# A change to a kernel

A Trainium2 kernel in raw Bass. Each change is traced through the code before it is run; then its result is given, and at the end why.

## The inputs

From the reference program:

~~~python
D_MODEL = 1024
BATCH = 1
SEQ = 256
DEPTH = 2
N_MIXERS = 2
N_A = (DEPTH + 1) // 2
N_B = DEPTH // 2
EPS = 1e-6
A_HEADS = 4
A_DQK = D_MODEL // 8
A_DV = D_MODEL // 4
A_CHUNK = 64
A_TOK = 2 * A_HEADS * A_DQK + 2 * A_HEADS * A_DV + 2 * A_HEADS
B_HEADS = 16
B_KV_HEADS = 2
B_GROUP = B_HEADS // B_KV_HEADS
B_HD = D_MODEL // 16
B_WINDOW = 128
B_BLOCK = 128
B_TOK = (B_HEADS + 2 * B_KV_HEADS) * B_HD
ROT_DIM = B_HD // 4
ROPE_THETA = 500000.0
N_MEM = 256
M_HEADS = 4
M_HD = D_MODEL // 8
M_Q = M_HEADS * M_HD
A_IN = A_TOK + M_Q
B_IN = B_TOK + M_Q
A_OUT = A_HEADS * A_DV + M_Q
B_OUT = B_HEADS * B_HD + M_Q
D_FF = 256 * ((8 * D_MODEL // 3 + 255) // 256)
HEAD_DIM = 64
BLOCK_Q = 128
NORM_EPS = 1e-6
MLA_HEADS = 8
MLA_Q_RANK = 256
MLA_KV_RANK = 128
MLA_NOPE = 64
MLA_ROPE = 32
MLA_V = 64
ROPE_BASE = 10000.0
DIFF_HEADS = 4
DIFF_QK = 64
DIFF_V = 2 * DIFF_QK
DIL_CONFIGS = ((128, 1), (512, 4), (2048, 16))
DIL_GROUPS = len(DIL_CONFIGS)
DIL_HEADS_PER_GROUP = 4
def setup_inputs(seed=0):
    out = dict(first_inputs(seed))
    for name, value in second_inputs(seed + 1).items():
        if name != "x":
            out[name + "_2"] = value
    return out
def setup_inputs(seed=0):
    import zlib
    import numpy as np
    out = dict(_drawn_inputs(seed))
    spreads = {}
    factors = {'mem_norm_g': 7.283,
     'xa_q_norm_g': 8.0,
     'xa_k_norm_g': 8.0,
     'a_h_norm_g': 2.908,
     'b_q_norm_g': 8.0,
     'b_k_norm_g': 8.0,
     'b_sinks': 38.272,
     'ev_cq_g_2': 5.752,
     'ev_ckv_g_2': 3.177,
     'ev_lam_k2_2': 34.456,
     'ffn_conv_b_2': 5.046,
     'ev_lam_q1_2': 8.0,
     'ev_lam_k1_2': 8.0,
     'ev_subln_g_2': 8.0,
     'ev_post_g_2': 3.341,
     'od_pre_g_2': 3.13,
     'od_post_g_2': 3.967,
     'ffn_post_g_2': 2.774}
    for name, (base, spread) in spreads.items():
        noise = np.random.default_rng([zlib.crc32(name.encode()), seed]).standard_normal(out[name].shape)
        drawn = base * np.exp(spread * noise) if base else spread * noise
        out[name] = __import__('jax').numpy.asarray(drawn.astype(out[name].dtype))
    for name, factor in factors.items():
        out[name] = (out[name] * factor).astype(out[name].dtype)
    return out
~~~

## The kernel

This version passes the check below. Parts that the changes do not touch are left out, as marked.

~~~python
from contextlib import ExitStack
import numpy as np
import concourse.bass as bass
from concourse import mybir
F32 = mybir.dt.float32
F32R = mybir.dt.float32r
I32 = mybir.dt.int32
ALU = mybir.AluOpType
ACT = mybir.ActivationFunctionType
AX = mybir.AxisListType.X
P = 128
D = 1024
T = 256
# ... lines 14 to 17 left out
BANK = 512
# ... lines 19 to 29 left out
OUT_TILES = {12: 1, 8: 1, 4: 2}
# ... lines 31 to 60 left out
        last = c.dve.tensor_tensor(c.wlo[:, slot, s], c.wraw[:, raw, s], c.whi[:, slot, s].bitcast(F32), ALU.subtract)
# ... lines 62 to 116 left out
        for _ in range(run - laps * RAW):
# ... lines 118 to 122 left out
        last = pe.matmul(out, a, b, start=start and i == 0, stop=stop and i == 2, skip_group_check=skip)
# ... lines 124 to 126 left out
    pe.matmul(bank, w_hi, x_both, start=k == 0, stop=False)
# ... lines 128 to 131 left out
def first_products_pe(c, cnt, banks, u, ready, late, groups=None, operands=None):
# ... lines 133 to 144 left out
        for g, (first, n) in enumerate(groups or ()):
# ... lines 146 to 150 left out
def feature_sums_pe(c, sq, first, counted=None):
# ... lines 152 to 159 left out
        last = c.pe.matmul(c.ps_sum[:, P:T], c.mean_d[:, :], v[:, P:T], start=False, stop=True).then_inc(c.sum_done, 1)
    return last
def busy_pe(c, n):
    for _ in range(n):
# ... lines 164 to 201 left out
    for g, (first, n) in enumerate(groups):
# ... lines 203 to 218 left out
def post_norm_dve(c, cnt, kind, gain, half=False):
# ... lines 220 to 225 left out
        first, n = groups[g]
        return v[:, first:first + n, :]
    def scaled(g):
        both = c.inv[:, :].unsqueeze(1).to_broadcast([P, groups[g][1], T])
# ... lines 230 to 234 left out
        first, n = groups[g]
# ... lines 236 to 267 left out
    act_step(c, cnt, c.act.activation(dst, src, ACT.Ln, bias=c.eps[:, 0:1]))
    return c.act.activation(dst, dst, ACT.Exp, scale=-0.5)
def inverse_act(c, cnt):
    c.act.wait_ge(c.sum_done, cnt.norm + 1)
    inverse_root_act(c, cnt, c.inv[:, :], c.ps_sum[:, 0:T]).then_inc(c.inv_ready, 1)
# ... lines 273 to 281 left out
def normed_dve(c, cnt, src, gain):
    for k in range(KD + 1):
        if k < KD:
            c.dve.scalar_tensor_tensor(c.xn[:, k, :], src[:, k, :], c.gains[:, gain + k:gain + k + 1],
                                       c.inv[:, :], ALU.mult, ALU.mult).then_inc(c.xn_ready, 1)
# ... lines 287 to 305 left out
def ffn_pe(c, cnt, name, wide):
    pe, u0, g0 = c.pe, FIRST_UNIT[name], cnt.out
    late = name in LATE_SCALED
    per = 2 if wide else 1
    def up(j, turn):
# ... lines 311 to 313 left out
        if g >= 4:
            pe.wait_ge(c.bank_free, g + per - 4 + step * per)
        banks = [c.ps_gemm[:, g % 4 + i, :] for i in range(per)]
# ... lines 317 to 327 left out
        last.then_inc(c.unit_done, 1)
# ... lines 329 to 339 left out
    for n in range(KD):
        pe.wait_ge(c.bank_free, g0 + n - 3)
        bank = c.ps_gemm[:, (g0 + n) % 4, :]
        for half in range(2):
# ... lines 344 to 351 left out
            last.then_inc(c.unit_done, 1)
    cnt.out = g0 + KD
    cnt.xn += KD
    cnt.ffn += 1
def hidden_slice(turn, j, rest):
    at = 2 * j * T + rest * T
# ... lines 358 to 361 left out
def ffn_act(c, cnt, name, conv, after, ahead):
    act, u0, g0 = c.act, FIRST_UNIT[name], cnt.out
# ... lines 364 to 377 left out
    def rounded(j, turn, step):
        act.wait_ge(c.hid_ready, NF * cnt.ffn + j + 1 + step)
        act.activation(c.h_flat[:, hidden_slice(turn, j, 0)], c.hid[:, j % 2, :], ACT.Copy).then_inc(c.hid_hi_ready, 1)
    def hidden(j, turn):
# ... lines 382 to 385 left out
        act.wait_ge(c.unit_done, u0 + j + 1 + step)
# ... lines 387 to 391 left out
        else:
            for side in range(2):
                act.activation(c.cv[:, j % 2, side, :], c.ps_gemm[:, (g0 + j) % 4, side * T:(side + 1) * T], ACT.Identity,
                               bias=tap(c, conv, j, side, 3, turn),
# ... lines 396 to 410 left out
    u0, g0 = u0 + NF, g0 + (NF if conv is not None else 2 * NF)
# ... lines 412 to 425 left out
    cnt.out = g0 + KD
    cnt.sq += KD
    cnt.split = min(u0 + 2 * KD + 1, c.units)
# ... lines 429 to 432 left out
def ffn_dve(c, cnt, name, conv, src, gain, ahead, post):
    dve, u0, g0 = c.dve, FIRST_UNIT[name], cnt.out
# ... lines 435 to 455 left out
        bank = c.ps_gemm[:, (g0 + j) % 4, :]
# ... lines 457 to 468 left out
    def summed(j, turn):
# ... lines 470 to 480 left out
        if late:
            dve.tensor_tensor(v, v, c.inv[:, :].unsqueeze(1).to_broadcast([P, 2, T]), ALU.mult).then_inc(c.scaled_ready, 1)
# ... lines 483 to 497 left out
    u0, g0 = u0 + NF, g0 + (NF if conv is not None else 2 * NF)
    for n in range(KD):
# ... lines 500 to 503 left out
        dve.wait_ge(c.unit_done, u0 + 2 * n + 2)
        bank = c.ps_gemm[:, (g0 + n) % 4, :]
# ... lines 506 to 528 left out
    cnt.out = g0 + KD
    cnt.sq += KD
    cnt.split = min(u0 + 2 * KD + 1, c.units)
# ... lines 532 to 557 left out
def dve_step(c, cnt, ins):
    cnt.step += 1
    ins.then_inc(c.dve_steps, 1)
    c.dve.wait_ge(c.dve_steps, cnt.step)
def next_bank(c, cnt):
    if cnt.out >= 4:
        c.pe.wait_ge(c.bank_free, cnt.out - 3)
    cnt.out += 1
    return c.ps_gemm[:, (cnt.out - 1) % 4, :]
def bank_of(c, g):
    return c.ps_gemm[:, g % 4, :]
def feature_tiles_pe(c, cnt, u, tiles, ks, x_hi, x_lo, ready=None, done=True, late=False, groups=None):
# ... lines 570 to 582 left out
    if done:
        last.then_inc(c.unit_done, 1)
def token_unit_pe(c, u, banks, width, ks, per, part, x_hi, x_lo, first_block=0, tts=(0, 1)):
# ... lines 586 to 593 left out
    if tts[-1]:
        last.then_inc(c.unit_done, 1)
def token_tiles_pe(c, cnt, u, units, width, ks, x_hi, x_lo, first_block=0):
    banks = [next_bank(c, cnt), next_bank(c, cnt)]
    for i in range(units):
        token_unit_pe(c, u + i, banks, width, ks, ks // units, i, x_hi, x_lo, first_block)
def split_for(split, c, cnt, u):
    split_below(split, c, cnt, u + 1 + SPLIT)
def take(c, cnt, u, dst, src_cols, scale=None, tt=None):
    split_for(split_lo, c, cnt, u)
    c.dve.wait_ge(c.unit_done, u + 1)
    src = bank_of(c, cnt.out)[:, src_cols] if not isinstance(src_cols, tuple) else src_cols[0](bank_of(c, cnt.out))
    if tt is not None:
        ins = c.dve.tensor_scalar(dst, src, c.inv_col[:, tt:tt + 1], None, ALU.mult)
    else:
        both = c.inv[:, :].unsqueeze(1).to_broadcast([P, 2, T])
        dst, src = (v.rearrange("p (k t) -> p k t", t=T) for v in (dst, src))
        if scale is None:
            ins = c.dve.tensor_tensor(dst, src, both, ALU.mult)
        else:
            ins = c.dve.scalar_tensor_tensor(dst, src, scale, both, ALU.mult, ALU.mult)
    ins.then_inc(c.bank_free, 1)
    cnt.out += 1
def copy_out(c, cnt, u, dst):
    split_for(split_lo, c, cnt, u)
    c.dve.wait_ge(c.unit_done, u + 1)
    c.dve.tensor_copy(dst, bank_of(c, cnt.out)).then_inc(c.bank_free, 1)
# ... lines 621 to 624 left out
        last = c.pe.transpose(c.ps_t[:, tt:tt + 1], c.inv[0:1, tt * P:(tt + 1) * P], c.ident[0:1, 0:1])
# ... lines 626 to 638 left out
def head_inverse_act(c, cnt, width):
# ... lines 640 to 642 left out
    inverse_root_act(c, cnt, c.hinv[:, 0:width], c.ps_sum[:, 0:width]).then_inc(c.hn_inv, 1)
    cnt.hi += 1
def head_sum_pe(c, cnt, mean, width, parts=1):
# ... lines 646 to 649 left out
    for i in range(parts):
        last = c.pe.matmul(c.ps_sum[:, 0:width], mean[:, :], c.hsq[:, i * width:(i + 1) * width],
# ... lines 652 to 654 left out
def head_inverse_dve(c, cnt):
    cnt.hn += 1
# ... lines 657 to 664 stand in the diff
        self.kept = self.cols // 2 if differ else self.cols
        self.blocks = self.kept // P
        self.groups = -(-self.blocks // 4)
def prob_block(c, job, slot, b):
    return c.ss[:, slot, b * P:(b + 1) * P]
# ... lines 670 to 685 stand in the diff
def turn_pe(c, cnt, job, n, g, two=0):
    c.pe.wait_ge(c.probs_ready, n + 1)
    c.pe.wait_ge(c.turned_taken, cnt.turn - 1 if two else cnt.turn)
    bank = turn_bank(c, cnt, two)
    for b in range(4 * g, min(4 * g + 4, job.blocks)):
        last = c.pe.transpose(bank[:, b % 4 * P:(b % 4 + 1) * P], prob_block(c, job, n % 3, b), c.ident[:, :])
    last.then_inc(c.turned, 1)
    cnt.turn += 1
def values_pe(c, cnt, job, bank):
    c.pe.wait_ge(c.turned_taken, cnt.turn)
    for view, terms in job.values:
        for a, (v, b) in enumerate(terms):
            last = c.pe.matmul(view(bank), v, c.pt[:, b * P:(b + 1) * P], start=a == 0, stop=a == len(terms) - 1)
    last.then_inc(c.values_done, 1)
def exps_act(c, job, n, bank):
    c.act.wait_ge(c.max_ready, n + 1)
    if n >= 3:
        c.act.wait_ge(c.values_done, n - 2)
    s, w = n % 3, job.width
# ... lines 705 to 711 stand in the diff
def turned_act(c, cnt, job, n, g, two=0):
    if n and g == 0:
# ... lines 714 to 718 left out
def outputs_act(c, cnt, job, n, bank):
    if job.raw is not None:
        return
    rows, y0, tiles, tok = job.y
    c.act.wait_ge(c.values_done, n + 1)
    src = bank[rows, 0:tiles * P].rearrange("p (n t) -> p n t", t=P)
    c.act.activation(c.y_hi[rows, y0:y0 + tiles, tok:tok + P], src, ACT.Copy).then_inc(c.y_hi_ready, 1)
    cnt.yh += 1
def maxima_dve(c, cnt, job, n, bank):
# ... lines 728 to 734 stand in the diff
        dve_step(c, cnt, dve.tensor_tensor(nm, nm, job.rows[2], ALU.min))
        dve.tensor_tensor(sd, job.sink, nm, ALU.add).then_inc(c.max_ready, 1)
    else:
        dve.tensor_scalar(nm, m, -job.scale, None, ALU.mult).then_inc(c.max_ready, 1)
def rounded_act_copy(c, twin, v):
# ... lines 740 to 746 stand in the diff
    den, sd = (c.small[:, s, a:a + h] for a in (32, 48))
    v3 = c.ss[:, s, 0:job.cols].rearrange("p (h w) -> p h w", w=w)
# ... lines 749 to 757 left out
        first, second = c.ss[:, s, 0:job.kept], c.ss[:, s, job.kept:job.cols]
        ins = dve.tensor_tensor(first, first, second, ALU.add)
    ins.then_inc(c.probs_ready, 1)
def outputs_dve(c, cnt, job, n, bank):
    if job.raw is None:
        rows, y0, tiles, tok = job.y
# ... lines 764 to 769 left out
    else:
        c.dve.wait_ge(c.values_done, n + 1)
        dst, tiles = job.raw
        c.dve.tensor_copy(dst, bank[:, 0:tiles * P].rearrange("p (n t) -> p n t", t=P)).then_inc(c.values_taken, 1)
# ... lines 774 to 781 left out
def attention_pe(c, cnt, jobs, after=None):
# ... lines 783 to 785 left out
    for i, job in enumerate(jobs):
# ... lines 787 to 799 left out
def attention_act(c, cnt, jobs, after=None, between=None, first=0):
# ... lines 801 to 804 left out
    for i, job in enumerate(jobs):
# ... lines 806 to 814 left out
def attention_dve(c, cnt, jobs, after=None, between=None, first=0):
# ... lines 816 to 823 left out
    for i, job in enumerate(jobs):
# ... lines 825 to 833 left out
def memory_jobs(c):
    jobs = []
    for tt in range(2):
        t = slice(tt * P, (tt + 1) * P)
        scores = [(h * T, T, [(c.mq[:, h, t], c.mem_k[:, h, :])]) for h in range(4)]
        values = [(lambda bank, h=h: bank[:, h * P:(h + 1) * P],
# ... lines 840 to 842 left out
def pair(v, i):
    return v[:, 2 * i:2 * i + 2, :].rearrange("p h t -> p (h t)")
# ... lines 845 to 855 left out
def project_pe(c, cnt, u0, ks, y_ready, first=0):
    c.pe.wait_ge(*y_ready)
    per = OUT_TILES[ks]
    for i in range(first, KD // per):
        feature_tiles_pe(c, cnt, u0 + i, per, ks, c.y_hi, c.y_lo)
def project_act(c, cnt, u0, ks, src, ahead=False):
    per = OUT_TILES[ks]
    wide = min(per, 2)
    for n in range(0, KD, wide):
        u = u0 + n // per
        split_below(split_hi, c, cnt, u + 3 if u < u0 + (KD - 1) // per else u + 2)
        bank = bank_of(c, cnt.out)
        cnt.out += 1
        for k in range(n, n + wide):
            if src is c.x:
                c.act.wait_ge(c.bank_free, cnt.out)
            else:
                c.act.wait_ge(c.unit_done, u + 1)
# ... lines 874 to 884 left out
def project_dve(c, cnt, u0, ks, post=None, ahead=None):
    per = OUT_TILES[ks]
    wide = min(per, 2)
    for n in range(0, KD, wide):
        u = u0 + n // per
        last = u0 + (KD - 1) // per
# ... lines 891 to 893 left out
        c.dve.wait_ge(c.unit_done, u + 1)
        bank = bank_of(c, cnt.out)[:, 0:wide * T]
# ... lines 896 to 922 left out
def memory_pe(c, cnt):
    bank = next_bank(c, cnt)
# ... lines 925 to 931 left out
    last.then_inc(c.unit_done, 1)
# ... lines 933 to 936 left out
    banks = [next_bank(c, cnt), next_bank(c, cnt)]
# ... lines 938 to 941 left out
def early_hi_act(c, cnt, dst, src, gain, first=None):
    for k in range(KD):
# ... lines 944 to 948 left out
        c.act.activation(dst[:, k, :], src[:, k, :], ACT.Identity, scale=c.gains[:, gain + k:gain + k + 1]).then_inc(c.xhi_ready, 1)
    cnt.xn += KD
    cnt.unscaled += KD
def early_lo_dve(c, cnt, dst, src, hi, gain, first=None):
# ... lines 953 to 977 left out
def memory_dve(c, cnt, gain, x_gain):
# ... lines 979 to 994 left out
    c.dve.wait_ge(c.unit_done, 4)
    for mt in range(2):
        c.dve.tensor_scalar(c.mem_v[:, mt, :], bank_of(c, cnt.out), c.inv_col[:, mt:mt + 1], None, ALU.mult).then_inc(c.bank_free, 1)
# ... lines 998 to 1008 left out
def mix_a_pe(c, cnt, a):
    pe, u0 = c.pe, FIRST_UNIT["mix_a"]
# ... lines 1011 to 1018 left out
    for side in range(2):
# ... lines 1020 to 1024 left out
    jobs, n, banks = memory_jobs(c), cnt.job, []
# ... lines 1026 to 1058 left out
        for i, row in enumerate((a.g, a.fm)):
# ... lines 1060 to 1064 left out
        last = pe.matmul(c.ps_s[:, h * T:(h + 1) * T], c.one_row[0:4, h, :], a.neg_m[0:4, :], start=True, stop=True)
# ... lines 1066 to 1072 left out
    for side in range(2):
# ... lines 1074 to 1081 left out
        last = pe.matmul(c.ps_s[:, h * P:(h + 1) * P], a.k[:, h, P:T], a.q[:, h, P:T], start=True, stop=True)
    last.then_inc(c.a_dots_done, 1)
    ring = cnt.out
    for _ in range(2):
# ... lines 1086 to 1098 left out
    for _ in range(2):
# ... lines 1100 to 1115 left out
    for t in range(2):
        out_part(t, parts[t], range(4, 8)).then_inc(c.unit_done, 1)
    project_pe(c, cnt, u0 + 14, 12, (c.a_y_split, 4), 2)
def mix_a_act(c, cnt, a):
    act, u0 = c.act, FIRST_UNIT["mix_a"]
    inverse_act(c, cnt)
    act.dma_start(a.norm_gain, c.dram["a_norm"].to_broadcast([P, D])).then_inc(c.a_gain_in, 16)
    g0 = cnt.out
# ... lines 1124 to 1135 left out
    jobs, n, ring = memory_jobs(c), cnt.job, cnt.out + 6
# ... lines 1137 to 1194 left out
def mix_a_dve(c, cnt, a, gain):
    dve, u0 = c.dve, FIRST_UNIT["mix_a"]
    inverse_dve(c, cnt)
    for i in range(6):
        dst, scale = ((c.mq, None), (a.q, P ** -0.5), (a.k, None))[i // 2]
# ... lines 1200 to 1209 left out
    bank = bank_of(c, cnt.out)
# ... lines 1211 to 1227 left out
    jobs, n = memory_jobs(c), cnt.job
    def values(chunk):
# ... lines 1230 to 1256 left out
        last = dve.tensor_scalar(a.w0[:, h, :], c.ps_s[:, h * T:(h + 1) * T], a.g_col[:, h:h + 1], 0.0, ALU.add, ALU.min)
    for h in range(A_HEADS):
        last = dve.tensor_scalar(a.w1[:, h, :], c.ps_s[:, h * T + P:(h + 1) * T], a.g_col[:, 4 + h:5 + h], 0.0,
                                 ALU.add, ALU.min)
# ... lines 1261 to 1322 left out
B_HD = 64
# ... lines 1324 to 1329 left out
    room, rows = Space(c.room), Space(c.spare[12, "hi"], c.spare[12, "lo"])
# ... lines 1331 to 1340 left out
    b.row, b.neg_row = room.take(2 * 16), room.take(2 * 16)
# ... lines 1342 to 1353 left out
def window_jobs(c, b):
    jobs = []
    for chunk in range(2):
        for blk, pairs, i0 in ((0, 4, 4 * chunk), (1, 2, 4 * chunk), (1, 2, 4 * chunk + 2)):
# ... lines 1358 to 1371 left out
            jobs.append(Job(2 * pairs, w, None, bias, scores, values, (slice(0, P), i0, pairs, blk * P),
                            sink=by_half(b.sinks[:, heads]), rows=(columns_, by_half(neg_row), by_half(b.neg_sinks[:, heads])),
                            needs=(c.b_turned_taken, 2 + 2 * chunk + blk)))
# ... lines 1375 to 1385 left out
        last = c.pe.transpose(bank[:, j * P:(j + 1) * P], src, c.ident[:, :])
# ... lines 1387 to 1397 left out
def mix_b_pe(c, cnt, b):
    pe, u0, g0 = c.pe, FIRST_UNIT["mix_b"], cnt.out
# ... lines 1400 to 1403 left out
    jobs, windows, n, banks = memory_jobs(c), window_jobs(c, b), cnt.job, []
    keys = c.ps_gemm[:, 2, :]
# ... lines 1406 to 1454 left out
def mix_b_act(c, cnt, b):
    act, u0 = c.act, FIRST_UNIT["mix_b"]
    inverse_act(c, cnt)
    for dst, src in ((b.gain, c.dram["b_gain"].to_broadcast([P, 2 * B_HD])), (b.mask, c.dram["b_mask"]),
                     (b.sinks, c.dram["b_sinks"].to_broadcast([P, 16])), (b.freq, c.dram["b_freq"].to_broadcast([P, B_ROT])),
                     (b.pos_raw, c.dram["positions"])):
        act.dma_start(dst, src).then_inc(c.b_in, 16)
    g0 = cnt.out
    jobs, windows, n = memory_jobs(c), window_jobs(c, b), cnt.job
# ... lines 1464 to 1473 left out
        first, heads = ((16, 2), (0, 8), (8, 8))[step]
# ... lines 1475 to 1488 left out
        act.activation(v, v, ACT.Exp, scale=-0.5).then_inc(c.b_roots_out, 1)
    keys = c.ps_gemm[:, 2, :]
# ... lines 1491 to 1537 left out
def mix_b_dve(c, cnt, b, gain):
    dve, u0, g0 = c.dve, FIRST_UNIT["mix_b"], cnt.out
    inverse_dve(c, cnt)
    jobs, windows, n = memory_jobs(c), window_jobs(c, b), cnt.job
# ... lines 1542 to 1548 left out
        for dst, v, table in ((r[0], x1, 0), (r[1], x2, 1), (r[2], x2, 2), (r[3], x1, 3)):
# ... lines 1550 to 1554 left out
    def sums(step):
        heads = (2, 8, 8)[step]
        v = b.k_row if step == 0 else b.row[:, 16 * (step - 1):16 * step]
        dve.wait_ge(c.b_squares_ready, step + 1)
        dve.tensor_reduce(v, b.sq[:, 0:2 * heads * B_HD].rearrange("p (h d) -> p h d", d=B_HD), AX, ALU.add).then_inc(c.b_roots_in, 1)
# ... lines 1560 to 1574 left out
    for part in TWO_PI_PARTS:
# ... lines 1576 to 1592 left out
    for table, angle, half in ((0, b.cos, 0), (1, b.sin, 1), (2, b.cos, 1), (3, b.sin, 0)):
        g = q_gain[:, half * B_ROT:(half + 1) * B_ROT].unsqueeze(1).to_broadcast([P, 2, B_ROT])
        last = dve.tensor_tensor(b.tables[table].rearrange("p (s d) -> p s d", s=2), angle.rearrange("p (s d) -> p s d", s=2), g, ALU.mult)
    dve_step(c, cnt, last)
    dve.wait_ge(c.unit_done, u0 + 3)
    for tt in range(2):
        bank, inv = bank_of(c, cnt.out), c.inv_col[:, tt:tt + 1]
# ... lines 1600 to 1602 left out
        dve.tensor_scalar(b.v[:, tt, :], bank[:, P:2 * P], inv, None, ALU.mult).then_inc(c.bank_free, 1)
# ... lines 1604 to 1633 left out
def exact_parts(value, bits, n):
    out = []
    for _ in range(n - 1):
        m, e = np.frexp(value)
        part = np.round(m * 2 ** bits) / 2 ** bits * 2.0 ** e
# ... lines 1639 to 1674 left out
    e.lam, e.pair, e.dots = s.take(4), s.take(2), s.take(2)
    return e
def latent_jobs(c, e):
    jobs = []
    for blk, heads in ((0, 8), (1, 4)):
# ... lines 1680 to 1682 left out
        bias = banked_bias(c, lambda h, n: mask, heads, w)
        for h0 in range(0, 8, heads):
            place = {h: h % 2 * (heads // 2) + (h - h0) // 2 for h in range(h0, h0 + heads)}
            scores = [(place[h] * w, w, [(e.qr[:, h // 4, q], e.kr[:, h % 4, 0:w])]) for h in place]
# ... lines 1687 to 1690 left out
            values = [(lambda bank, a=h % 2 * B_HD, b=(h - h0) // 2 * P: bank[a:a + B_HD, b:b + P],
# ... lines 1692 to 1695 left out
def differential_jobs(c, e):
    jobs = []
    for blk, heads in ((0, 4), (1, 2)):
        w = P * (blk + 1)
        q = slice(blk * P, (blk + 1) * P)
        for h0 in range(0, 4, heads):
            table = e.alibi_r.rearrange("p (h r t) -> p h r t", r=2, t=T)
            bias = banked_bias(c, lambda h, n: table[:, h0:h0 + n, h // n, T - w:T], 2 * heads, w)
            halves = [slice(r * B_HD, (r + 1) * B_HD) for r in range(2)]
            scores = [((r * heads + h - h0) * w, w, [(e.dq[halves[r], h, q], e.dk[halves[r], h, 0:w])])
                      for h in range(h0, h0 + heads) for r in range(2)]
            values = [(lambda bank, b=(h - h0) * P: bank[:, b:b + P],
# ... lines 1708 to 1712 left out
def mix_e_pe(c, cnt, e):
    pe, u0 = c.pe, FIRST_UNIT["mix_e"]
# ... lines 1715 to 1723 left out
    jobs = differential_jobs(c, e) + latent_jobs(c, e)
    banks = [next_bank(c, cnt), next_bank(c, cnt)]
# ... lines 1726 to 1728 left out
    pe.matmul(c.ps_sum[:, 0:2], c.ones[0:64, :], e.pair[0:64, :], start=True, stop=True).then_inc(c.e_lambda_dots, 1)
    pe.wait_ge(c.bank_free, cnt.out - 2)
    pe.wait_ge(c.exp_ready, cnt.job)
    pe.wait_ge(c.rounded, 4)
# ... lines 1733 to 1750 left out
def zero_keys(c, name, buffers):
    c.pool.wait_ge(c.inv_ready, NORMS.index(name) + 1)
    for buf in buffers:
        c.pool.memset(buf, 0.0).then_inc(c.zeroed, 1)
def mix_e_act(c, cnt, e):
    act, u0 = c.act, FIRST_UNIT["mix_e"]
    inverse_act(c, cnt)
    for dst, name in ((e.cos, "e_cos"), (e.sin, "e_sin"), (e.mask, "e_mask"), (e.alibi, "e_alibi"),
                      (e.lam[0:64, :], "e_lam")):
        act.dma_start(dst, c.dram[name]).then_inc(c.e_tables_in, 16)
    g0 = cnt.out
# ... lines 1762 to 1779 left out
    jobs = differential_jobs(c, e) + latent_jobs(c, e)
    act.wait_ge(c.e_lambda_dots, 1)
    act.activation(e.dots, c.ps_sum[:, 0:2], ACT.Exp).then_inc(c.e_lambda_exp, 1)
# ... lines 1783 to 1786 left out
    first = cnt.job
# ... lines 1788 to 1799 left out
def mix_e_dve(c, cnt, e, gain):
    dve, u0 = c.dve, FIRST_UNIT["mix_e"]
    inverse_dve(c, cnt)
    def copies(u, pieces, late=True):
        split_below(split_lo, c, cnt, min(u + 3, u0 + 11))
        dve.wait_ge(c.unit_done, u + 1)
        bank = bank_of(c, cnt.out)
        for dst, rows, cols in pieces:
# ... lines 1808 to 1817 left out
    every, one, two, both = slice(0, P), slice(0, T), slice(T, 2 * T), slice(0, 2 * T)
    flat = lambda v: v.rearrange("p k t -> p (k t)")
    keys = lambda h, cols: [(e.dk[:, h, :], every, cols)]
    def latent(k):
        dve.scalar_tensor_tensor(e.latent[:, k, :], e.latent[:, k, :], c.gains[:, G_CQ + k:G_CQ + k + 1],
                                 c.hinv[:, 0:T], ALU.mult, ALU.mult).then_inc(c.e_latent_ready, 1)
        if k:
            dve.wait_ge(c.e_latent_ready, k + 1)
            dve.tensor_copy(e.pair[:, 0:1], c.eps[:, 0:1]).then_inc(c.hn_used, 1)
# ... lines 1827 to 1842 left out
    dve.wait_ge(c.zeroed, 1)
# ... lines 1844 to 1849 left out
    dve.tensor_tensor(e.pair[0:64, :], pairs[:, :, 0], pairs[:, :, 1], ALU.mult).then_inc(c.e_lambda_rows, 1)
# ... lines 1851 to 1855 left out
        rows = slice(32 * j, 32 * j + 32)
# ... lines 1857 to 1863 left out
    dve.wait_ge(c.unit_done, u0 + 9)
    for tt in range(2):
        dve.tensor_scalar(e.dv[:, tt, :], bank_of(c, cnt.out), c.inv_col[:, tt:tt + 1], None, ALU.mult).then_inc(c.bank_free, 1)
# ... lines 1867 to 1870 left out
    for dst, table in ((e.qr, e.cos), (e.qs, e.sin)):
        bank = bank_of(c, cnt.out).rearrange("p (k t) -> p k t", t=T)
        dve.tensor_tensor(dst, bank, table.unsqueeze(1).to_broadcast([P, 2, T]), ALU.mult).then_inc(c.bank_free, 1)
# ... lines 1874 to 1896 left out
    project_dve(c, cnt, u0 + 11, 8, c.gain_of["mix_e_post"])
O_GROUPS = ((128, 1), (512, 4), (2048, 16))
# ... lines 1899 to 1915 stand in the diff
        n = blk + 1
# ... lines 1917 to 1931 stand in the diff
    for i in range(8):
        feature_tiles_pe(c, cnt, u0 + i, 2, KD, c.xhi, c.xlo, (c.xlo_ready, cnt.xn + 1) if i == 0 else None, late=True,
                         groups=POST_GROUPS["late"] if i == 0 else None)
        if i == 1:
# ... lines 1936 to 1948 stand in the diff
    k0, k1 = thirds(o.keep)
    for side in range(2):
        bank = next_bank(c, cnt)
# ... lines 1952 to 1956 left out
    bank = next_bank(c, cnt)
# ... lines 1958 to 1961 left out
    pe.wait_ge(c.bank_free, cnt.out)
    pe.wait_ge(c.o_probs_ready, 1)
# ... lines 1964 to 1996 stand in the diff
    attention_act(c, cnt, dilated_jobs(c, o), lambda i: split_for(split_hi, c, cnt, u0 + 11))
    project_act(c, cnt, u0 + 12, 4, c.xn)
def mix_o_dve(c, cnt, o, gain):
    dve, u0 = c.dve, FIRST_UNIT["mix_o"]
    inverse_dve(c, cnt)
    flat = lambda v: v.rearrange("p k t -> p (k t)")
    strict = c.s_lt_t[:, :].unsqueeze(1).to_broadcast([P, 4, P])
# ... lines 2004 to 2019 stand in the diff
        for tt in range(2):
            dve.tensor_scalar(o.v[:, tt, chunk * 4 * P:(chunk + 1) * 4 * P], bank_of(c, cnt.out), c.inv_col[:, tt:tt + 1],
# ... lines 2022 to 2048 stand in the diff
        ins = dve.tensor_tensor(v, v, bank_of(c, cnt.out), ALU.add)
        ins.then_inc(c.bank_free, 1)
        cnt.out += 1
    values(0)
    dve.wait_ge(c.o_exp_ready, 1)
    a0, a1 = thirds(o.arg)
    dve_step(c, cnt, dve.tensor_tensor(a0[:, :, 0:P], a0[:, :, 0:P], strict, ALU.mult))
    dve.tensor_tensor(a1, a1, strict, ALU.mult).then_inc(c.o_probs_ready, 1)
# ... lines 2057 to 2063 left out
def tables(i):
# ... lines 2065 to 2068 left out
    slopes = np.repeat(2.0 ** (-2.0 * np.arange(1, 5)), 2)[None, :, None]
    out["e_alibi"] = np.where(dist >= 0, -dist, MASKED)[:, None, :] * slopes * B_HD ** 0.5
    out["e_lam"] = np.stack([i[f"ev_lam_{n}_2"][0] for n in ("q1", "k1", "q2", "k2")], axis=1)
    angle = np.arange(T, dtype=np.float32)[None] * (
        10000.0 ** (-np.arange(16, dtype=np.float32) / np.float32(16))).astype(np.float32)[:, None]
    cos, sin = np.cos(angle), np.sin(angle)
    out["e_cos"] = np.tile(np.concatenate([cos, cos]), (4, 1))
    out["e_sin"] = np.tile(np.concatenate([-sin, sin]), (4, 1))
# ... lines 2077 to 2084 stand in the diff
G_XA = len(NORMS) * KD
G_CQ, G_CKV, G_SUB = G_XA + 4, G_XA + 6, G_XA + 7
GAINS = G_XA + 8
# ... lines 2088 to 2092 left out
class Space:
    def __init__(self, *regions):
        self.regions = [[r, 0] for r in regions]
    def take(self, n):
        for r in self.regions:
            if r[1] + n <= r[0].shape[1]:
                r[1] += n
                self.last = r
                return r[0][:, r[1] - n:r[1]]
        raise AssertionError(f"no room for {n}")
    def twin(self, c, n):
        assert self.last[0] is c.room
        return c.room_r[:, self.last[1] - n:self.last[1]]
    def cube(self, a, b):
        return self.take(a * b).rearrange("p (a b) -> p a b", b=b)
# ... lines 2108 to 2126 left out
def build(nc, h):
    ctx = ExitStack()
    with ctx:
# ... lines 2130 to 2132 left out
        def twin(name, cols, rounded):
            at = -(-nc.sbuf_base // 32) * 32
            first = sb(name, cols)
            return first, nc.alloc_sbuf_tensor_at("s_" + name + "_r", [P, rounded], F32R, offset=at)
        def cube(t, b):
            return t[:, :].rearrange("p (a b) -> p a b", b=b)
# ... lines 2139 to 2177 left out
        ps_gemm = ctx.enter_context(nc.psum_tensor("ps_gemm", [P, 4 * BANK], F32))
# ... lines 2179 to 2183 left out
        def sem(name):
            return ctx.enter_context(nc.semaphore(name))
# ... lines 2186 to 2193 left out
        c.unit_done = sem("unit_done")
# ... lines 2195 to 2203 left out
        c.zeroed = sem("zeroed")
# ... lines 2205 to 2223 left out
        c.hn_sq = sem("hn_sq")
        c.hn_sum = sem("hn_sum")
# ... lines 2226 to 2231 stand in the diff
        c.probs_ready = sem("probs_ready")
        c.turned = sem("turned")
# ... lines 2234 to 2280 left out
        c.o_tables_in = sem("o_tables_in")
# ... lines 2282 to 2298 left out
        views = {n: m[3](c) for n, m in mix.items()}
# ... lines 2300 to 2305 left out
        def _(pool):
            c.pool = pool
            pool.wait_ge(c.x_in, 16)
            for name, dst in constants.items():
                pool.dma_start(dst[:, :], h[name]).then_inc(c.const_in, 16)
            pool.dma_start(c.w_gate[:, :, :], h["w_gate"]).then_inc(c.const_in, 16)
# ... lines 2312 to 2318 stand in the diff
            load_first_half(c, 0)
            for k in range(0, KD, 2):
# ... lines 2321 to 2336 left out
        def _(pe):
# ... lines 2338 to 2348 left out
        def _(act):
# ... lines 2350 to 2365 left out
        def _(dve):
# ... lines 2367 to 2382 left out
def tiles(w, cols, per):
    b = columns(w, cols)
    return [b[:, i:i + per].reshape(P, -1) for i in range(0, b.shape[1], per)]
def rows(w, cols, width, per):
    ks = w.shape[0] // P
    out = []
    for i in range(0, len(cols), width):
        b = w[:, cols[i:i + width]].reshape(ks, P, width).transpose(1, 0, 2)
        out += [b[:, k:k + per].reshape(P, -1) for k in range(0, ks, per)]
    return out
# ... lines 2393 to 2404 left out
def pack(i):
    units = []
# ... lines 2407 to 2422 left out
    cols = np.r_[0:384, np.tile(384 + np.arange(32), 4), np.tile(384 + turn, 4), 416:1440]
    units += tiles(w, cols[:12 * P], 2) + tiles(w, cols[12 * P:], 1) + rows(w, np.arange(1440, 1952), 512, 4)
    q = 96 * np.arange(8)[:, None]
    cols = np.r_[(q + np.arange(64)).ravel(), (q + 64 + np.arange(32)).ravel(), (q + 64 + turn).ravel()]
    units += tiles(i["ev_w_uq_2"][0], cols, 8)
    kv = 128 * np.arange(8)[:, None]
    w = i["ev_w_ukv_2"][0]
    units += [np.concatenate([w[:, (kv + np.arange(64)).ravel()], w[:, (kv + 64 + np.arange(64)).ravel()]], axis=1)]
# ... lines 2431 to 2437 stand in the diff
    out = {"stream": np.concatenate([np.ascontiguousarray(u).reshape(-1) for u in units])}
    gains = [i["mem_norm_g"], i["ffn1_norm_g"][0], i["mix_norm_g"][0], i["ffn2_norm_g"][0], i["ffn1_norm_g"][1],
# ... lines 2440 to 2443 left out
    out["gains"] = np.concatenate([column_tile(g) for g in gains], axis=1)
    taps = np.concatenate([i["ffn_conv_w_2"], i["ffn_conv_b_2"][:, None]], axis=1)
# ... lines 2446 to 2473 left out
~~~

## The check

Each version is built for the chip and then run in the instruction-level simulator with its race detector on. The run must end, and the outputs must be finite and agree with the reference within bounds. A version can fail by a data race, a semaphore race, a deadlock, NaN or inf, wrong values, a read of memory that it has not written, or a refusal by the build. The simulator fills memory that was never written with NaN and refuses most reads of bytes that still belong to an earlier tile.

## Change 1, to the kernel above

~~~diff
--- before.py
+++ after.py
@@ -657,8 +657,9 @@
     c.dve.wait_ge(c.hn_inv, cnt.hn)
 class Job:
     def __init__(self, heads, width, scale, bias, scores, values, y, sink=None, differ=False, raw=None, rows=None,
-                 needs=None):
+                 needs=None, stride=None, swapped=()):
         self.heads, self.width, self.scale, self.bias = heads, width, scale, bias
+        self.stride, self.swapped = stride or width, swapped
         self.scores, self.values, self.y, self.sink, self.differ, self.raw = scores, values, y, sink, differ, raw
         self.rows, self.needs = rows, needs
         self.cols = heads * width
@@ -670,16 +671,21 @@
 def scores_pe(c, job, n, bank):
     if job.needs is not None:
         c.pe.wait_ge(*job.needs)
-    for first, ident, bias in job.bias:
+    for first, ident, bias, fresh in job.bias:
         cols = bias.shape[1] if len(bias.shape) == 2 else bias.shape[1] * bias.shape[2]
         out = bank[:, first:first + cols]
         if len(bias.shape) == 3:
             out = out.rearrange("p (h w) -> p h w", w=bias.shape[2])
-        c.pe.matmul(out, ident, bias, start=True, stop=False, skip_group_check=True)
+        c.pe.matmul(out, ident, bias, start=fresh, stop=False, skip_group_check=True)
     for first, width, pairs in job.scores:
         for a, (q, k) in enumerate(pairs):
             last = c.pe.matmul(bank[:, first:first + width], q, k, start=a == 0 and not job.bias, stop=a == len(pairs) - 1,
                                skip_group_check=bool(job.bias))
+    if job.swapped:
+        last.then_inc(c.rows_done, 1)
+        c.pe.wait_ge(c.rows_done, job.swapped[0])
+        for first, width, q, k in job.swapped[1]:
+            last = c.pe.matmul(bank[:, first:first + width], q, k, start=False, stop=True, skip_group_check=True)
     last.then_inc(c.scores_ready, 1)
 def turn_bank(c, cnt, two):
     return c.ps_gemm[:, two, :] if two and cnt.turn % 2 else c.ps_t
@@ -705,7 +711,7 @@
     if job.sink is not None:
         c.act.activation(c.small[:, s, 48:48 + job.heads], c.small[:, s, 48:48 + job.heads], ACT.Exp)
     for h in range(job.heads):
-        last = c.act.activation(c.ss[:, s, h * w:(h + 1) * w], bank[:, h * w:(h + 1) * w], ACT.Exp,
+        last = c.act.activation(c.ss[:, s, h * w:(h + 1) * w], bank[:, h * job.stride:h * job.stride + w], ACT.Exp,
                                 scale=job.scale if job.rows is None else job.rows[0][h],
                                 bias=c.small[:, s, 16 + h:17 + h], accum_out=c.small[:, s, 32 + h:33 + h])
     last.then_inc(c.exp_ready, 1)
@@ -728,7 +734,8 @@
     dve, s, h = c.dve, n % 3, job.heads
     dve.wait_ge(c.scores_ready, n + 1)
     m, nm, sd = (c.small[:, s, a:a + h] for a in (0, 16, 48))
-    dve_step(c, cnt, dve.tensor_reduce(m, bank[:, 0:job.cols].rearrange("p (h w) -> p h w", w=job.width), AX, ALU.max))
+    heads = bank[:, 0:h * job.stride].rearrange("p (h w) -> p h w", w=job.stride)[:, :, 0:job.width]
+    dve_step(c, cnt, dve.tensor_reduce(m, heads, AX, ALU.max))
     if job.rows is not None:
         m, nm, sd = (v.rearrange("p (r i) -> p r i", r=2) for v in (m, nm, sd))
         dve_step(c, cnt, dve.tensor_tensor(nm, m, job.rows[1], ALU.mult))
@@ -740,7 +747,7 @@
     c.act.activation(twin, v, ACT.Copy).then_inc(c.rounded, 1)
 def banked_bias(c, view, heads, w):
     per = BANK // w
-    return [(i * BANK, c.ident_r[:, :], view(i * per, per)) for i in range(heads // per)]
+    return [(i * BANK, c.ident_r[:, :], view(i * per, per), True) for i in range(heads // per)]
 def divide_dve(c, cnt, job, n):
     dve, s, h, w = c.dve, n % 3, job.heads, job.width
     dve.wait_ge(c.exp_ready, n + 1)
@@ -1899,17 +1906,21 @@
 def space_o(c):
     o = Core()
     s = Space(c.spare[9, "hi"], c.spare[9, "lo"], c.room, c.xn2, c.mem_k2, c.mem_v2)
-    o.bias0 = s.take(4 * 3 * P)
     o.keep = s.take(6 * T)
-    o.sk = s.cube(4, T)
+    o.k = s.cube(6, T)
+    o.sk = s.cube(2, T)
     o.q = s.cube(8, T)
-    o.k = s.cube(12, T)
-    o.bias1 = s.take(4 * 3 * T)
+    o.bias = s.take(2 * 4 * 3 * T)
+    o.bias_r = s.twin(c, 2 * 4 * 3 * T).rearrange("p (s j g t) -> p s j g t", s=2, j=4, t=T)
     o.v = s.cube(2, D)
     o.z, o.arg = c.work[:, 0:6 * T], c.work[:, 6 * T:12 * T]
     return o
 def thirds(v):
     return v[:, 0:4 * T].rearrange("p (h t) -> p h t", t=T), v[:, 4 * T:6 * T].rearrange("p (h t) -> p h t", t=P)
+O_PLACE = (0, 2, 1)
+def dilated_rows(g, j):
+    r = j % 2 if g != 1 else 1 - j % 2
+    return slice(r * B_HD, (r + 1) * B_HD)
 def dilated_jobs(c, o):
     jobs = []
     for blk, heads in ((0, 2), (1, 1)):
@@ -1917,15 +1928,22 @@
         w = P * n
         q = slice(blk * P, (blk + 1) * P)
         for j0 in range(0, 4, heads):
-            table, b0 = o.bias1 if blk else o.bias0, j0 * 3 * w
-            bias = [(i, c.ident[:, :], table[:, b0 + i:b0 + min(i + BANK, 6 * P)]) for i in range(0, 6 * P, BANK)]
-            scores = [(((j - j0) * 3 + g) * w, w, [(o.q[:, 2 * g + j // 2, q], o.k[:, 4 * g + j, 0:w])])
-                      for j in range(j0, j0 + heads) for g in range(3)]
+            if blk:
+                pieces = [(0, j0, slice(0, 2)), (BANK, j0, slice(2, 3))]
+            else:
+                pieces = [(0, j0, slice(0, 3)), (BANK, j0 + 1, slice(0, 3))]
+            bias = [(first, c.ident_r[:, :], o.bias_r[:, part, j, gs, T - w:T], part == 0)
+                    for first, j, gs in pieces for part in range(2)]
+            place = lambda g, j: ((j - j0) * BANK + O_PLACE[g] * w, w)
+            heads_ = lambda g, j: (o.q[dilated_rows(g, j), 2 * g + j // 2, q], o.k[dilated_rows(g, j), 2 * g + j // 2, 0:w])
+            scores = [(*place(g, j), [heads_(g, j)]) for g in ((0, 1, 2) if blk else (0, 2)) for j in range(j0, j0 + heads)]
+            swapped = () if blk else (j0 // 2 + 1, [(*place(1, j), *heads_(1, j)) for j in range(j0, j0 + heads)])
             values = [(lambda bank, r=j % 2: bank[r * B_HD:(r + 1) * B_HD, 0:P],
-                       [(o.v[:, kt, (4 * g + j) * B_HD:(4 * g + j + 1) * B_HD], ((j - j0) * 3 + g) * n + kt)
+                       [(o.v[:, kt, (4 * g + j) * B_HD:(4 * g + j + 1) * B_HD], ((j - j0) * 3 + O_PLACE[g]) * n + kt)
                         for g in range(3) for kt in range(n)]) for j in range(j0, j0 + heads)]
             rows = slice(0, P) if heads == 2 else slice(j0 % 2 * B_HD, (j0 % 2 + 1) * B_HD)
-            jobs.append(Job(heads, 3 * w, B_HD ** -0.5, bias, scores, values, (rows, j0 // 2, 1, blk * P)))
+            jobs.append(Job(heads, 3 * w, B_HD ** -0.5, bias, scores, values, (rows, j0 // 2, 1, blk * P),
+                            stride=3 * w if blk else BANK, swapped=swapped))
     return jobs
 def mix_o_pe(c, cnt, o):
     pe, u0, g0 = c.pe, FIRST_UNIT["mix_o"], cnt.out
@@ -1936,13 +1954,13 @@
             inverse_columns_pe(c, cnt)
         if i == 2:
             pe.wait_ge(c.bank_free, g0 + 2)
-            for side in range(2):
-                bank = next_bank(c, cnt)
-                for j in (2 * side, 2 * side + 1):
-                    last = pe.matmul(bank[:, j % 2 * T:(j % 2 + 1) * T], o.sk[:, j, 0:P], o.q[:, 6 + j // 2, :], start=True, stop=True)
-            bank = next_bank(c, cnt)
-            for j in range(4):
-                last = pe.matmul(bank[:, j * P:(j + 1) * P], o.sk[:, j, P:T], o.q[:, 6 + j // 2, P:T], start=True, stop=True)
+            banks = [next_bank(c, cnt) for _ in range(4)]
+            for first in (0, P):
+                for j in range(4):
+                    rows, w = slice(j % 2 * B_HD, (j % 2 + 1) * B_HD), T - first
+                    out = banks[2 * (first // P) + j % 2][:, j // 2 * w:(j // 2 + 1) * w]
+                    last = pe.matmul(out, o.sk[rows, j // 2, first:first + P], o.q[rows, 6 + j // 2, first:T],
+                                     start=True, stop=True)
             last.then_inc(c.o_z_done, 1)
     cnt.xn += KD
     pe.wait_ge(c.o_keep_ready, 1)
@@ -1964,33 +1982,39 @@
     a0, a1 = thirds(o.arg)
     bank = next_bank(c, cnt)
     for j in range(4):
-        rows, a = slice(j % 2 * B_HD, (j % 2 + 1) * B_HD), j // 2 * T
+        rows, a, at = slice(j % 2 * B_HD, (j % 2 + 1) * B_HD), j // 2 * T, j % 2 * 2 + j // 2
         v = slice(12 * B_HD + j * B_HD, 13 * B_HD + j * B_HD)
-        pe.matmul(bank[rows, a:a + P], o.v[:, 0, v], a0[:, j, 0:P], start=True, stop=True)
-        pe.matmul(bank[rows, a + P:a + T], o.v[:, 0, v], a0[:, j, P:T], start=True, stop=False)
-        last = pe.matmul(bank[rows, a + P:a + T], o.v[:, 1, v], a1[:, j, :], start=False, stop=True)
+        pe.matmul(bank[rows, a:a + P], o.v[:, 0, v], a0[:, at, 0:P], start=True, stop=True)
+        pe.matmul(bank[rows, a + P:a + T], o.v[:, 0, v], a0[:, at, P:T], start=True, stop=False)
+        last = pe.matmul(bank[rows, a + P:a + T], o.v[:, 1, v], a1[:, at, :], start=False, stop=True)
     last.then_inc(c.o_values_done, 1)
     pe.wait_ge(c.inv_columns, cnt.columns)
     jobs = dilated_jobs(c, o)
-    pe.wait_ge(c.o_tables_in, 32)
+    pe.wait_ge(c.rounded, 4 + 2)
     first_scores_pe(c, cnt, jobs)
     attention_pe(c, cnt, jobs)
     project_pe(c, cnt, u0 + 12, 4, (c.values_taken, cnt.job))
 def mix_o_act(c, cnt, o):
     act, u0, g0 = c.act, FIRST_UNIT["mix_o"], cnt.out
     inverse_act(c, cnt)
-    for dst, name in ((o.bias0, "o_bias0"), (o.bias1, "o_bias1")):
-        act.dma_start(dst, c.dram[name]).then_inc(c.o_tables_in, 16)
+    act.dma_start(o.bias, c.dram["o_bias"]).then_inc(c.o_tables_in, 16)
     split_for(split_hi, c, cnt, u0 + 3)
     act.wait_ge(c.o_abs_ready, 1)
     act_step(c, cnt, act.activation(o.arg, o.arg, ACT.Exp, scale=-1.0))
     split_for(split_hi, c, cnt, u0 + 4)
     act.activation(o.arg, o.arg, ACT.Ln, bias=1.0).then_inc(c.o_soft_ready, 1)
+    split_for(split_hi, c, cnt, u0 + 5)
+    act.wait_ge(c.o_tables_in, 16)
+    flat = o.bias_r.rearrange("p s j g t -> p (s j g t)")
+    for part in range(2):
+        s = slice(part * 12 * T, (part + 1) * 12 * T)
+        rounded_act_copy(c, flat[:, s], o.bias[:, s])
+        split_for(split_hi, c, cnt, u0 + 6 + part)
     split_for(split_hi, c, cnt, u0 + 8)
-    act.wait_ge(c.bank_free, g0 + 14)
+    act.wait_ge(c.bank_free, g0 + 15)
     act.activation(o.arg, o.arg, ACT.Exp).then_inc(c.o_exp_ready, 1)
     split_below(split_hi, c, cnt, u0 + 13)
-    cnt.out += 8 + 4 + 6
+    cnt.out += 8 + 4 + 7
     act.wait_ge(c.o_values_done, 1)
     act.activation(c.y_hi[:, 2:4, :], bank_of(c, cnt.out).rearrange("p (n t) -> p n t", t=P), ACT.Copy).then_inc(c.o_y_hi, 1)
     cnt.out += 1
@@ -2004,16 +2028,8 @@
     k0, k1 = thirds(o.keep)
     def queries(i, q):
         take(c, cnt, u0 + i, pair(o.q, q // 2), slice(0, 2 * T))
-    def keys(i, dst, h):
-        split_for(split_lo, c, cnt, u0 + i)
-        dve.wait_ge(c.unit_done, u0 + i + 1)
-        bank = bank_of(c, cnt.out)
-        for r in range(2):
-            rows = slice(r * B_HD, (r + 1) * B_HD)
-            last = dve.tensor_tensor(dst[rows, h + r:h + 4:2, :], bank[rows, :].rearrange("p (k t) -> p k t", t=T),
-                                     c.inv[rows, :].unsqueeze(1).to_broadcast([B_HD, 2, T]), ALU.mult)
-        last.then_inc(c.bank_free, 1)
-        cnt.out += 1
+    def keys(i, g):
+        take(c, cnt, u0 + i, pair(o.k, g), slice(0, 2 * T))
     def values(chunk):
         split_below(split_lo, c, cnt, u0 + 11 + 2 * chunk)
         dve.wait_ge(c.unit_done, u0 + 10 + 2 * chunk)
@@ -2022,27 +2038,26 @@
                               None, ALU.mult).then_inc(c.bank_free, 1)
             cnt.out += 1
     queries(0, 6)
-    dve.wait_ge(c.zeroed, 3)
-    keys(1, o.sk, 0)
+    take(c, cnt, u0 + 1, pair(o.sk, 0), slice(0, 2 * T))
     inverse_columns_dve(c, cnt)
     queries(2, 0)
     dve.wait_ge(c.o_z_done, 1)
-    for i in range(3):
-        dve.tensor_scalar(o.z[:, i * 2 * T:(i + 1) * 2 * T], bank_of(c, cnt.out), B_HD ** -0.5, None,
+    for first, w in ((0, 2 * T), (2 * T, 2 * T), (4 * T, T), (5 * T, T)):
+        dve.tensor_scalar(o.z[:, first:first + w], bank_of(c, cnt.out)[:, 0:w], B_HD ** -0.5, None,
                           ALU.mult).then_inc(c.bank_free, 1)
         cnt.out += 1
     dve.wait_ge(c.bank_free, cnt.out)
     dve.scalar_tensor_tensor(o.arg, o.z, -1.0, o.z, ALU.mult, ALU.max).then_inc(c.o_abs_ready, 1)
     queries(3, 2)
     queries(4, 4)
-    keys(5, o.k, 0)
+    keys(5, 0)
     dve.wait_ge(c.o_soft_ready, 1)
     dve_step(c, cnt, dve.scalar_tensor_tensor(o.arg, o.z, 0.0, o.arg, ALU.min, ALU.subtract))
-    keys(6, o.k, 4)
+    keys(6, 1)
     dve_step(c, cnt, dve.tensor_tensor(o.keep, o.arg, o.z, ALU.subtract))
     dve_step(c, cnt, dve.tensor_tensor(k0[:, :, 0:P], k0[:, :, 0:P], strict, ALU.mult))
     dve.tensor_tensor(k1, k1, strict, ALU.mult).then_inc(c.o_keep_ready, 1)
-    keys(7, o.k, 8)
+    keys(7, 2)
     dve.wait_ge(c.o_after_done, 1)
     for i in range(3):
         v = o.arg[:, i * 2 * T:(i + 1) * 2 * T]
@@ -2077,8 +2092,10 @@
     slopes = (2.0 ** (-8.0 * np.arange(1, 13) / 12)).reshape(3, 4).T[None, :, :, None]
     seen = np.stack([(dist >= 0) & (dist <= w) & (dist % d == 0) for w, d in O_GROUPS], axis=1)
     bias = np.where(seen[:, None], -dist[:, None, None] * slopes * B_HD ** 0.5, MASKED)
-    out["o_bias1"] = bias.reshape(P, -1)
-    out["o_bias0"] = bias[..., P:].reshape(P, -1)
+    bias = np.stack([bias[:, :, O_PLACE.index(i)] for i in range(3)], axis=2).astype(np.float32).reshape(P, -1)
+    m, e = np.frexp(bias)
+    high = np.ldexp(np.round(m * 2 ** 12) / 2 ** 12, e).astype(np.float32)
+    out["o_bias"] = np.concatenate([high, bias - high], axis=1)
     return out
 HID_AT = 184288
 ROOM = 6700
@@ -2226,6 +2243,7 @@
         c.hn_inv = sem("hn_inv")
         c.hn_used = sem("hn_used")
         c.scores_ready = sem("scores_ready")
+        c.rows_done = sem("rows_done")
         c.max_ready = sem("max_ready")
         c.exp_ready = sem("exp_ready")
         c.rounded = sem("rounded")
@@ -2312,7 +2330,6 @@
             pool.dma_start(c.one_row[0:4, :, :], h["one_row"]).then_inc(c.const_in, 16)
             pool.dma_start(c.gate_bias[0:4, :], h["gate_bias"]).then_inc(c.const_in, 16)
             zero_keys(c, "mix_e", (views["mix_e"].kr,))
-            zero_keys(c, "mix_o", (views["mix_o"].sk, views["mix_o"].k))
         @block_.sync
         def _(sp):
             c.sp = sp
@@ -2431,7 +2448,8 @@
     units += out_units(i["ev_w_out_2"][0])
     units += ffn_units(i["ffn_w_up_2"][0], i["ffn_w_down_2"][0])
     w = i["od_w_in_2"][0]
-    units += tiles(w, np.r_[2304:2816, 0:1536], 2) + rows(w, np.r_[1536:2304, 2816:3072], 512, 4)
+    heads = np.concatenate([256 * g + 64 * (j ^ (g == 1)) + np.arange(64) for g in range(3) for j in range(4)])
+    units += tiles(w, np.r_[2304:2816, heads, 768 + heads], 2) + rows(w, np.r_[1536:2304, 2816:3072], 512, 4)
     units += out_units(i["od_w_out_2"][0])
     units += ffn_units(i["ffn_w_up_2"][1], i["ffn_w_down_2"][1])
     assert [u.shape[1] for u in units] == SIZES
~~~

### Trace

**Step 1. The hunks in order.**
- `Job` gains `stride` (default `width`) and `swapped` (default `()`).
- `scores_pe` unpacks 4-tuples of bias with a `fresh` start flag, and gains a second pass gated by `rows_done`.
- `exps_act` and `maxima_dve` read heads at `job.stride`.
- `banked_bias` appends `True`.
- `space_o` resizes `keep`, `k`, `sk`, `q` and `v`, and adds `bias` with twin `bias_r`.
- `dilated_jobs` contracts over 64 partitions and reorders g by `O_PLACE`.
- `mix_o_pe` uses four z banks instead of three, reindexes the probabilities, and waits on `rounded`.
- `mix_o_act` issues one table DMA and two rounding copies; its bank constants rise by one.
- `mix_o_dve` takes keys whole and drops the `zeroed` wait.
- `tables` builds `o_bias`; `rows_done` is added; a `zero_keys` call is removed; `pack` permutes columns.

**Step 2. Space.** Takes in order are keep 1536, k 1536, sk 512, q 2048, bias 6144, v 2048: 13824 columns, against 14336 before. `twin` asserts that bias lies in `c.room`, and `ROOM = 6700`. How wide are the spare regions? That is not printed. The old order (1536, 1536, 1024, 2048, 3072, 3072, 2048) fills 4096 + 4096 + 6144 exactly if each spare is 4096. With spares of 3072 the old takes also fit, with v going to `xn2`. In both cases the new keep, k, sk and q stay in the spares and bias gets room 0:6144. Spares of 2048 would have left no room for the old `bias1`, unless `xn2` held 3072. The column count of `room_r` is left out, so a slice to 6144 cannot be confirmed.

**Step 3. Weight columns against tiles.** Units 2 to 4 hold q for g = 0 to 2, and units 5 to 7 hold k. For g=1 the position j holds head `j ^ 1`, so head 0 sits in rows 64:128 of tile 0 and head 1 in rows 0:64. `dilated_rows(1, 0)` gives r = 1 and `dilated_rows(1, 1)` gives r = 0. For g = 0 and 2, r = j%2. `queries(3, 2)` fills `o.q[:, 2:4]` and `keys(6, 1)` fills `o.k[:, 2:4]`, which are exactly indices `2*g + j//2`. The layout agrees.

**Step 4. Bias table.** `bias` is (P, 4, 3, T). The stack puts at place i the group `O_PLACE.index(i)`, namely 0, 2, 1. The table is 12T columns, and high plus low make 24T = 6144, equal to `o.bias`. For block 0, `T - w:T` is columns 128:256, which is the old `bias[..., P:]`. For block 1 the pieces are places 0 and 1 (512 columns at 0) and place 2 (256 columns at `BANK`); each stays within one bank. `high` keeps 12 fraction bits and the remainder goes in the second part. Each bank gets its first part with start=True and its second with start=False, so the second adds: the Trainium skill's PSUM page says a first matmul clears the bank's bits and sets those it writes.

**Step 5. Do different row tiles write one bank at once?** The PSUM page makes that a collision which software must prevent.
- Block 0, j0=0, first pass: (g0,j0) rows 0:64 to bank 0; (g0,j1) rows 64:128 to bank 1; (g2,j0) rows 0:64 to bank 0 at 128; (g2,j1) rows 64:128 to bank 1. Each bank sees one row tile.
- Second pass: (g1,j0) rows 64:128 to bank 0 at 256 and (g1,j1) rows 0:64 to bank 1. Before these stands `c.pe.wait_ge(c.rows_done, job.swapped[0])`.
- The increment sits on (g2,j1), the last of the first pass. Does it cover (g2,j0) in bank 0? The TensorE page says matmuls complete in program order and that one increment on the last is sound.
- Counts: jobs j0 = 0 and 2 wait for 1 and 2, and each raises the count once, before its wait. Nothing else printed raises it.
- Block 1, j0=3: g0 at 0 and g2 at 256, rows 64:128, bank 0; g1 at 512, rows 0:64, bank 1. No swap is needed.

The full-row bias matmuls precede half-row products in the same bank. They share row groups with each half, and the stream starts and completes in order. Mixed-size overlap is not measured on that page, so a small doubt stays.

**Step 6. Reading the scores.** In block 0 the heads lie at 0 and 512, width 384. `maxima_dve` views 1024 columns as (2, 512) and keeps 0:384, so the unwritten columns 384:512 are not read. `exps_act` reads 0:384 and 512:896 and writes `ss` at 0 and 384. Value block indices `((j-j0)*3 + O_PLACE[g])*n + kt` match: g=1, j=j0+1, n=1 gives block 5, columns 640:768. For other jobs stride equals width, so old addresses remain.

**Step 7. The z banks.** After unit 2, PE's `cnt.out` is g0+3. The four `next_bank` calls wait for `bank_free` at g0, g0+1, g0+2 and g0+3. The last needs DVE's `queries(2, 0)`, which precedes `dve.wait_ge(c.o_z_done, 1)` and needs only unit 2, already issued. Can that wait for ever? No: the inverse columns were issued at i=1, so nothing DVE needs lies behind it.

Writes: j=0 and 2 (rows 0:64) go to banks 0 and 2; j=1 and 3 (rows 64:128) to banks 1 and 3. One row tile per bank. DVE copies 512, 512, 256 and 256 columns. Positions are therefore heads 0, 2, 1, 3, and `at = j % 2 * 2 + j // 2` gives 0, 2, 1, 3 for j = 0 to 3. Both `thirds` parts agree.

**Step 8. Bank counts.** Eight units, four z banks and three later banks make 15, matching `act.wait_ge(c.bank_free, g0 + 15)`. Four value banks bring 19, matching `8 + 4 + 7`. PE and DVE count by loop. Whether `attention_pe`'s unseen lines assume a fixed physical bank, now shifted by one, cannot be read.

**Step 9. New table path.** The DMA raises `o_tables_in` by 16; ACT waits 16, then two copies of 3072 columns raise `rounded` to 6 if earlier users total 4. `mix_e_pe` waits 4, and PE here waits `4 + 2`. The earlier total is not printed. The copies rewrite the same bytes elementwise under the rounded dtype before PE reads them. The intervening `split_for` calls go to u0+5, 6, 7, then 8, in rising order, and add no dependency on PE's bias wait, which is later.

**Step 10. Removed zeroing.** `sk` and `k` were padded because all 128 rows were contracted; now each product takes only the 64 rows of its head, and `take` writes all 128 partitions of every slice. `mix_e` still gets its single `zeroed` increment, and the wait for 3 is gone with its buffers. PE reads `sk` and `q` after `bank_free` at g0+2, which both takes raise on completion.

**Step 11. Builder side.** `window_jobs` builds its bias in lines left out; if it makes 3-tuples by hand the unpack fails, while through `banked_bias` it is updated. The DRAM declaration of `o_bias` is also unseen.

**Step 12. Weighing.** No printed line leads to a failure. The riskiest new access is the g=1 product into a bank just written from the other row half, closed by `c.pe.wait_ge(c.rows_done, job.swapped[0])`. Remaining risk lies in the unseen `room_r` width, bias tuples and fixed bank assumptions. The forecast is a pass.

Verdict before the run: it passes the check (chance of passing: 77 in 100).

### Result

The version passed the check.

## Why change 1 passed

A near version failed with a data race:

~~~text
PsumBankConflict: PSUM bank conflict (core 0): PE WRITE(ps_gemm) and the earlier PE WRITE(ps_gemm) both use PSUM bank 0, partitions 0-31, and nothing orders them: the earlier instruction is PE instruction #8335 and engine PE is only synchronized with PE instructions through #8282. PSUM collision: two Tensor Engine matmuls from different row tiles (stationary operands at SBUF partitions 64 and 0, tiling mode 64x128) write the same PSUM bank quadrant (partitions 0-127 and 0-127) without ordering. The PE array runs different row tiles of one tiling mode concurrently; on trn2 this is NRT error 1004 (PSUM_COLLISION) at 4 or more fp32 columns per matmul and silently wrong sums at 1-2 columns.
[cut]
~~~

From that version to this one (the hunks that bear on the fault; 6 others are left out):

~~~diff
--- before.py
+++ after.py
@@ -682,4 +682,9 @@
             last = c.pe.matmul(bank[:, first:first + width], q, k, start=a == 0 and not job.bias, stop=a == len(pairs) - 1,
                                skip_group_check=bool(job.bias))
+    if job.swapped:
+        last.then_inc(c.rows_done, 1)
+        c.pe.wait_ge(c.rows_done, job.swapped[0])
+        for first, width, q, k in job.swapped[1]:
+            last = c.pe.matmul(bank[:, first:first + width], q, k, start=False, stop=True, skip_group_check=True)
     last.then_inc(c.scores_ready, 1)
 def turn_bank(c, cnt, two):
@@ -1930,7 +1935,8 @@
             bias = [(first, c.ident_r[:, :], o.bias_r[:, part, j, gs, T - w:T], part == 0)
                     for first, j, gs in pieces for part in range(2)]
-            scores = [((j - j0) * BANK + O_PLACE[g] * w, w,
-                       [(o.q[dilated_rows(g, j), 2 * g + j // 2, q], o.k[dilated_rows(g, j), 2 * g + j // 2, 0:w])])
-                      for g in ((0, 1, 2) if blk else (0, 2, 1)) for j in range(j0, j0 + heads)]
+            place = lambda g, j: ((j - j0) * BANK + O_PLACE[g] * w, w)
+            heads_ = lambda g, j: (o.q[dilated_rows(g, j), 2 * g + j // 2, q], o.k[dilated_rows(g, j), 2 * g + j // 2, 0:w])
+            scores = [(*place(g, j), [heads_(g, j)]) for g in ((0, 1, 2) if blk else (0, 2)) for j in range(j0, j0 + heads)]
+            swapped = () if blk else (j0 // 2 + 1, [(*place(1, j), *heads_(1, j)) for j in range(j0, j0 + heads)])
             values = [(lambda bank, r=j % 2: bank[r * B_HD:(r + 1) * B_HD, 0:P],
                        [(o.v[:, kt, (4 * g + j) * B_HD:(4 * g + j + 1) * B_HD], ((j - j0) * 3 + O_PLACE[g]) * n + kt)
@@ -1949,10 +1955,11 @@
         if i == 2:
             pe.wait_ge(c.bank_free, g0 + 2)
-            banks = [next_bank(c, cnt) for _ in range(3)]
-            for j, first in ((1, P), (3, P), (1, 0), (2, 0), (0, 0), (3, 0), (0, P), (2, P)):
-                rows = slice(j % 2 * B_HD, (j % 2 + 1) * B_HD)
-                out = banks[2][:, j * P:(j + 1) * P] if first else banks[j // 2][:, j % 2 * T:(j % 2 + 1) * T]
-                last = pe.matmul(out, o.sk[rows, j // 2, first:first + P], o.q[rows, 6 + j // 2, first:T],
-                                 start=True, stop=True)
+            banks = [next_bank(c, cnt) for _ in range(4)]
+            for first in (0, P):
+                for j in range(4):
+                    rows, w = slice(j % 2 * B_HD, (j % 2 + 1) * B_HD), T - first
+                    out = banks[2 * (first // P) + j % 2][:, j // 2 * w:(j // 2 + 1) * w]
+                    last = pe.matmul(out, o.sk[rows, j // 2, first:first + P], o.q[rows, 6 + j // 2, first:T],
+                                     start=True, stop=True)
             last.then_inc(c.o_z_done, 1)
     cnt.xn += KD
~~~

The easiest place to break is two 64-row products writing one PSUM bank from different row halves. The PSUM page states that different row tiles must not access one bank at the same time and that software must order them. The TensorE page adds that tiles at different row positions overlap, though they start and complete in program order.

The near version's message shows that issue order is not enough: stationary operands at partitions 64 and 0, both writing PSUM bank 0 through `ps_gemm`, with nothing ordering them. It names no source pair. The likely one is the z products: the old loop ran `(1, 0), (2, 0), (0, 0)`, so heads 1 and 0 wrote `banks[0]` from rows 64:128 and 0:64. The old dilated order `(0, 2, 1)` had the same flaw, since g=1 uses the other half.

This version removes both. `banks[2 * (first // P) + j % 2]` gives each bank a single row half. In block 0 of the dilated scores the g=1 products still share a bank, but only after `last.then_inc(c.rows_done, 1)` and `c.pe.wait_ge(c.rows_done, job.swapped[0])`, with targets 1 and 2. Block 1 needs no wait: g=1 sits at column 512, in the next bank.

The trace in hindsight. The forecast was right. Step 5 decided it, and step 7 did the same for the z products; together they close the hazard that the near version's message names.

Step 1 is false in "resizes `keep`, `k`, `sk`, `q` and `v`": only `k` (12 to 6 rows of T) and `sk` (4 to 2) change size. `keep` stays 6T, `q` 8T and `v` 2 by D.

Steps 2, 8, 9 and 11 rested on left-out lines: the spare and `room_r` widths, `attention_pe`, the earlier `rounded` total, and how `window_jobs` builds its bias. The pass settles these for the simulator. It also accepts the full-row bias matmuls followed by half-row products, the doubt left in step 5; no chip run of that is shown.

To carry over. When a full-row contraction is split into 64-row products, list the row half of every matmul writing each PSUM bank; where two halves of one tiling mode meet in one bank and quadrant, look for a completed-semaphore wait or an explicit drain between them, not just issue order.
